# A change to a kernel

A Trainium2 kernel in raw Bass. Each change is traced through the code before it is run; then its result is given, and at the end why.

## The inputs

From the reference program:

~~~python
D_MODEL = 1024
BATCH = 1
SEQ = 256
DEPTH = 2
CHUNK = 64
Q_BLOCK = 128
EPS = 1e-6
MASK_VALUE = -1e30
TINY = 1e-30
H_A = 4
DK_A = D_MODEL // 16
DV_A = 2 * DK_A
ROT_DIM = DK_A // 4
ROPE_THETA = 500000.0
H_B = 4
DK_B = D_MODEL // 16
DV_B = D_MODEL // 16
C_WIDTH = D_MODEL // 4
CONV_WIDTH = 3
D_MIX = H_A * DV_A + H_B * DV_B + C_WIDTH
SPLIT_SIZES = (H_A * 2 * DK_A, H_A * 2 * DK_A, H_A * DV_A,
               H_B * DK_B, H_B * DK_B, H_B * DV_B, H_B * DV_B,
               C_WIDTH, C_WIDTH, C_WIDTH)
D_IN = H_A * (4 * DK_A + DV_A) + H_B * (2 * DK_B + 2 * DV_B) + 3 * C_WIDTH
N_GROUPS = 4
EXPERTS_PER_GROUP = 8
N_EXPERTS = N_GROUPS * EXPERTS_PER_GROUP
TOP_K_INNER = 2
D_EXPERT = D_MODEL // 2
MOE_BLOCK = 256
kernel_name = "hymba_style_hybrid_diffattn_hgrn2_shortconv_hmoe"
_drawn_inputs = setup_inputs
def setup_inputs(seed: int = 0) -> dict:
    key = jax.random.key(seed)
    ks = jax.random.split(key, 24)
    f32 = jnp.float32
    def nrm(k, shape, scale):
        return jax.random.normal(k, shape, f32) * scale
    def gain(k, shape):
        return 1.0 + 0.02 * jax.random.normal(k, shape, f32)
    x = jax.random.normal(ks[0], (BATCH, SEQ, D_MODEL), f32)
    offsets = jax.random.randint(ks[1], (BATCH, 1), 0, 64, dtype=jnp.int32) * CHUNK
    positions = (offsets + jnp.arange(SEQ, dtype=jnp.int32)[None, :]).astype(jnp.int32)
    return {
        "x": x,
        "positions": positions,
        "norm_mix_g": gain(ks[2], (DEPTH, D_MODEL)),
        "w_in": nrm(ks[3], (DEPTH, D_MODEL, D_IN), D_MODEL ** -0.5),
        "attn_q_norm_g": gain(ks[4], (DEPTH, DK_A)),
        "attn_k_norm_g": gain(ks[5], (DEPTH, DK_A)),
        "lambda_q1": nrm(ks[6], (DEPTH, DK_A), 0.1),
        "lambda_k1": nrm(ks[7], (DEPTH, DK_A), 0.1),
        "lambda_q2": nrm(ks[8], (DEPTH, DK_A), 0.1),
        "lambda_k2": nrm(ks[9], (DEPTH, DK_A), 0.1),
        "attn_subln_g": gain(ks[10], (DEPTH, DV_A)),
        "hgrn_lower_bounds": nrm(ks[11], (DEPTH, H_B * DK_B), 0.5),
        "hgrn_norm_g": gain(ks[12], (DEPTH, DV_B)),
        "conv_w": nrm(ks[13], (DEPTH, CONV_WIDTH, C_WIDTH), CONV_WIDTH ** -0.5),
        "w_out": nrm(ks[14], (DEPTH, D_MIX, D_MODEL), D_MIX ** -0.5),
        "norm_ffn_g": gain(ks[15], (DEPTH, D_MODEL)),
        "router_group_w": nrm(ks[16], (DEPTH, D_MODEL, N_GROUPS), D_MODEL ** -0.5),
        "router_group_b": nrm(ks[17], (DEPTH, N_GROUPS), 0.01),
        "router_expert_w": nrm(ks[18], (DEPTH, D_MODEL, N_EXPERTS), D_MODEL ** -0.5),
        "router_expert_b": nrm(ks[19], (DEPTH, N_EXPERTS), 0.01),
        "expert_w_gate": nrm(ks[20], (DEPTH, N_EXPERTS, D_MODEL, D_EXPERT), D_MODEL ** -0.5),
        "expert_w_up": nrm(ks[21], (DEPTH, N_EXPERTS, D_MODEL, D_EXPERT), D_MODEL ** -0.5),
        "expert_w_down": nrm(ks[22], (DEPTH, N_EXPERTS, D_EXPERT, D_MODEL), D_EXPERT ** -0.5),
    }
def setup_inputs(seed=0):
    import zlib
    import numpy as np
    out = dict(_drawn_inputs(seed))
    spreads = {}
    factors = {'attn_k_norm_g': 2.931,
     'hgrn_lower_bounds': 2.819,
     'hgrn_norm_g': 4.457,
     'router_group_b': 14.993,
     'router_expert_b': 10.726,
     'lambda_q2': 3.245,
     'attn_subln_g': 3.07,
     'norm_ffn_g': 3.719}
    for name, (base, spread) in spreads.items():
        noise = np.random.default_rng([zlib.crc32(name.encode()), seed]).standard_normal(out[name].shape)
        drawn = base * np.exp(spread * noise) if base else spread * noise
        out[name] = __import__('jax').numpy.asarray(drawn.astype(out[name].dtype))
    for name, factor in factors.items():
        out[name] = (out[name] * factor).astype(out[name].dtype)
    return out
~~~

## The kernel

This version passes the check below. Parts that the changes do not touch are left out, as marked.

~~~python
import math
from contextlib import ExitStack
import numpy as np
import concourse.bass as bass
from concourse import mybir
F32 = mybir.dt.float32
I32 = mybir.dt.int32
U32 = mybir.dt.uint32
ALU = mybir.AluOpType
ACT = mybir.ActivationFunctionType
AX = mybir.AxisListType.X
ds = bass.ds
# ... lines 13 to 20 stand in the diff
        self.sem, self.per, self.credit = sem, per, credit
    def after(self, turn, n):
        return turn * self.per + (n + self.credit)
class Chain:
    def __init__(self, signal, turn):
        self.own, self.turn, self.sem, self.n = signal, turn, signal.sem, 0
    def step(self):
        self.n += 1
        return self.sem
    def last(self):
        return self.own.after(self.turn, self.n)
    def end(self):
        assert self.n == self.own.per, (self.sem, self.n, self.own.per)
def hybrid_trunk(nc, a, out):
    DEPTH, D = a["norm_mix_g"].shape
    SEQ = a["x"].shape[1]
    D_IN = a["w_in"].shape[2]
    TI = SEQ // P
    KT = D // P
    DK = a["attn_q_norm_g"].shape[1]
    DV = a["attn_subln_g"].shape[1]
    HA = 4
    HC = 2 * HA
# ... lines 44 to 49 left out
    NE = a["router_expert_w"].shape[2]
# ... lines 51 to 55 left out
    CAP = 32
    UG = 4
    GROUPS = NE // UG
    MAXX = SEQ * NK // CAP
    R = 6
    AHEAD, IN_MAPS, IN_WORK, IN_HT = R, R + 1, R + 2, R + 3
    SLOT = 4096
# ... lines 63 to 65 left out
    ctx = ExitStack()
    with ctx:
        def sb(name, shape, dt=F32):
            return ctx.enter_context(nc.sbuf_tensor(name, shape, dt))
        def sig(name, per, credit=0):
            return Signal(ctx.enter_context(nc.semaphore(name)), per, credit)
# ... lines 72 to 76 left out
        ident = sb("ident", [P, P])
        before = sb("before", [P, P])
        ones = sb("ones", [P, P])
# ... lines 80 to 91 left out
        gmix = sb("gmix", [P, DEPTH, KT])
# ... lines 93 to 101 left out
        hg = work[:, 0:6, :]
# ... lines 103 to 109 left out
        G_, Q_, KEY_, D_, Z0_ = 0, 1, 2, 3, 4
# ... lines 111 to 114 left out
        bq, bf, aq, cbT, ccT, cxT = u[:, 0, :], u[:, 1, :], u[:, 2:6, :], u[:, 10, :], u[:, 11, :], u[:, 12, :]
# ... lines 116 to 120 left out
        ob = hg[:, Z0_, :]
# ... lines 122 to 131 stand in the diff
        rt, rt2, rt3 = u[:, 9, :], u[:, 10, :], u[:, 11, :]
# ... lines 133 to 153 left out
        ssq, rstd = col(0, 2), col(4, 2)
# ... lines 155 to 159 left out
        codes, gates = col(128, 4), col(132, 4)
        xcodes = col(304, 4)
# ... lines 162 to 172 left out
        expsum = col(248, 2)
# ... lines 174 to 180 stand in the diff
                    (c_cx, 256, 0)]
        WOUT = (1, 2)
        def slots_of(i):
            return (3, 4, 5) if i % 2 == 0 else (0, 1, 2)
        FIRST = [(3, 4, 5), (0, AHEAD, IN_MAPS), (1, 2, IN_WORK), (0, AHEAD, IN_MAPS)]
        def slot(s):
            if s == IN_MAPS:
                return maps[:, :, :].rearrange("p m n -> p (m n)")
            if s == IN_WORK:
                return work[:, 0:8, :].rearrange("p m n -> p (m n)")
            return ring[:, s, :]
        def down_tiles(s, half_in_ht=False):
            tiles = slot(s).rearrange("p (j n) -> p j n", j=4)
            early = hT[:, :, :].rearrange("p (j k) t -> p j (k t)", j=2)
            return [(early if half_in_ht and j < 2 else tiles)[:, j, :] for j in range(4)]
        def loads(s, i):
            if s == IN_HT:
# ... lines 198 to 215 stand in the diff
        qk_sq, qk_ok = sig("qk_sq", 2), sig("qk_ok", 2)
        qkt_ps, qkt_sb = sig("qkt_ps", 4), sig("qkt_sb", 4)
# ... lines 218 to 220 left out
        gate_sum, gate_rec, gate_ok = sig("gate_sum", 1), sig("gate_rec", 1), sig("gate_ok", 1)
# ... lines 222 to 228 stand in the diff
        top_e, exp_e, picks_ok = sig("top_e", 1), sig("exp_e", 1), sig("picks_ok", 1)
        rank_ps, routed = sig("rank_ps", 1), sig("routed", 1)
        class Experts:
            def __init__(self, t, full):
# ... lines 233 to 237 left out
                self.ye_ps, self.ye_act, self.ye_dve = sig(t + "ye_ps", 4, 2), sig(t + "ye_act", 4), sig(t + "ye_dve", 4)
# ... lines 239 to 249 stand in the diff
            e.wait_ge(routed.sem, routed.after(l, 1))
            settle(e)
# ... lines 252 to 259 stand in the diff
        def by_feature(name):
            return a[name].rearrange("l (p k) -> p l k", k=KT)
        @block.sync
        def _(e):
            def mixer_section(l, n):
                c0, width, s = SECTIONS[n]
# ... lines 266 to 275 stand in the diff
            mixer_section(0, 1)
            for n, name in enumerate(("lambda_q1", "lambda_k1", "lambda_q2", "lambda_k2")):
                e.dma_start(lamv[:, n, :, :], rows(name)).then_inc(params_in.sem, 16)
# ... lines 279 to 290 left out
            for l in range(DEPTH):
                w_out = a["w_out"][l:l + 1].rearrange("l (k p) n -> p (l k) n", k=KT)
                def part(full, s, ex, n):
                    if n < 2:
                        src = a[("expert_w_gate", "expert_w_up")[n]][l:l + 1, ds(ex, 1)].rearrange("l e (p k) n -> p (l e k n)", k=KT)
                        e.dma_start(slot(s), src).then_inc(full[s].sem, 16)
                    else:
                        src = a["expert_w_down"][l:l + 1, ds(ex, 1)].rearrange("l e (p j) n -> p (l e j) n", p=P)
                        e.dma_start(slot(s).rearrange("p (j n) -> p j n", j=4), src).then_inc(full[s].sem, 16)
# ... lines 300 to 302 left out
                def unit(full, S, turn, i, ex):
                    sg, su, sd = slots_of(i)
                    e.wait_ge(S.gu_ps.sem, S.gu_ps.after(turn, i - 1))
                    part(full, sg, ex, 0)
                    part(full, su, ex, 1)
                    e.wait_ge(S.ye_ps.sem, S.ye_ps.after(turn, i - 1))
                    part(full, sd, ex, 2)
# ... lines 310 to 357 left out
                count, prior = extra_groups(e, l)
                with e.If(count > 0):
                    with e.Fori(0, count) as t:
                        e.wait_ge(main.x_added.sem, main.x_added.after(l * GROUPS + GROUPS - 1, 0))
                        for i in range(UG):
                            ex = e.value_load(xinfo[0:1, l:l + 1, ds(t * UG + (2 + i), 1)], min_val=0, max_val=NE - 1)
# ... lines 364 to 386 stand in the diff
                    y, t = (v.rearrange("p (c t) -> p c t", c=2) for v in (cxT, tap))
                    G.tensor_tensor(y[:, :, back:SEQ], y[:, :, back:SEQ], t[:, :, 0:SEQ - back], ALU.add).then_inc(c.step(), 1)
# ... lines 389 to 439 left out
        def _(e):
# ... lines 441 to 445 left out
            def transposed_rows(i, rows):
                for half in range(2):
# ... lines 448 to 454 stand in the diff
                        for i in range(TI):
                            last = T.matmul(bank[half][:, k * P:k * P + P], h[:, i, 4 * half + k, :], sel[:, i, :],
# ... lines 457 to 465 stand in the diff
                        e.wait_ge(S.full[sg].sem, loaded(sg, i))
                        e.wait_ge(S.full[su].sem, loaded(su, i))
# ... lines 468 to 481 left out
                    early = order is OVERLAPPED and i == UG - 1
                    if early:
                        e.wait_ge(S.full[IN_HT].sem, loaded(IN_HT, i))
                    down = down_tiles(sd, early)
                    for j in range(4):
                        for q in range(4):
# ... lines 488 to 504 stand in the diff
                    return ring[:, s, 0:KT * width].rearrange("p (k n) -> p k n", k=KT)
# ... lines 506 to 510 left out
                def project_columns(W, b, pair):
                    for c in range(2):
                        for k in range(KT):
                            c0 = pair * 256 + c * P
                            last = T.matmul(bank[b][:, c * SEQ:c * SEQ + SEQ], W[:, k, c0:c0 + P], hT[:, k, :],
# ... lines 516 to 522 stand in the diff
                        left, right = hg[:, KEY_, :], hg[:, Q_, :]
# ... lines 524 to 566 left out
                e.wait_ge(ht_sb.sem, ht_sb.after(l, 4))
                if l == 0:
                    e.wait_ge(rows_in.sem, 32)
# ... lines 570 to 575 stand in the diff
                project_rows(W, 7, 1)
                proj_read(2)
                level(0)
                W = section(2)
# ... lines 580 to 700 left out
                def turn_loaded(g):
                    return lambda s, i: ring_full[s].after(l, 16 * (loads(s, UG - 1) + i // 2 - 1)) + g * 32
                with e.Fori(1, GROUPS - 1) as g:
                    experts(main, l * GROUPS + g, IN_TURN, slots_of, turn_loaded(g))
                count, prior = extra_groups(e, l)
                with e.If(count > 0):
# ... lines 707 to 719 stand in the diff
                        A(sil[i % 2], bank[GU_BANK[i % 2]][:, 0:P], ACT.Exp, scale=-1.0).then_inc(S.gu_exp.sem, 1)
                        continue
                    e.wait_ge(S.ye_ps.sem, S.ye_ps.after(turn, i + 1))
                    for q in range(2):
                        last = A(ye[CAP * i:CAP * i + CAP, 2 * P * q:2 * P * q + 2 * P], bank[5][CAP * q:CAP * q + CAP, 0:2 * P], ACT.Copy)
                    last.then_inc(S.ye_act.sem, 1)
            for l in range(DEPTH):
                def row_squares(n, i):
                    if n:
                        e.wait_ge(sums_ok.sem, sums_ok.after(l, n))
                    A(x_junk, x[:, i, :], ACT.Square, accum_out=ssq[:, i:i + 1]).then_inc(sums_ok.sem, 1)
# ... lines 731 to 737 stand in the diff
                    e.wait_ge(z_diff.sem, z_diff.after(l, n))
                    Z = hg[:, Z0_ + n % 2, :]
                    if n == 8:
# ... lines 741 to 743 left out
                        A(zv[:, :, 3, :], dv[:, :, 3, :], ACT.Exp).then_inc(z_exp.sem, 1)
                        return
                    zv, dv, gv = (t.rearrange("p (b o t) -> p b o t", o=2, t=LEVELS[n]) for t in (Z, hg[:, D_, :], hg[:, G_, :]))
# ... lines 747 to 753 stand in the diff
# ... lines 754 to 771 left out
                def oa_squares(i):
# ... lines 773 to 775 left out
                    for hd in range(HA):
# ... lines 777 to 787 stand in the diff
                    A(sinb[:, :, :], ang.rearrange("p (i n) -> p i n", i=TI), ACT.Sin)
# ... lines 789 to 798 stand in the diff
                A(hg[:, G_, :], hg[:, G_, :], ACT.Ln)
                A(hg[:, Z0_, :], hg[:, Z0_, :], ACT.Ln, scale=1.0 / LN_CUT).then_inc(hg_act.sem, 1)
# ... lines 801 to 819 left out
# ... lines 820 to 826 stand in the diff
                copy_out(11)
# ... lines 828 to 864 left out
                count, prior = extra_groups(e, l)
                with e.If(count > 0):
# ... lines 867 to 873 stand in the diff
            TT, TS, STT = V.tensor_tensor, V.tensor_scalar, V.scalar_tensor_tensor
# ... lines 875 to 902 left out
            def rotations():
# ... lines 904 to 927 left out
                TS(turn_n, angc, math.pi, -2 * math.pi, ALU.is_gt, ALU.mult).then_inc(prol.step(), 1)
                e.wait_ge(prol.sem, prol.last())
# ... lines 930 to 938 stand in the diff
                    TS(gat[:, i, :], iota[:, :], codes[:, i:i + 1], gates[:, i:i + 1], ALU.is_equal, ALU.mult).then_inc(c.step(), 1)
# ... lines 940 to 945 left out
# ... lines 946 to 952 stand in the diff
                for half in range(2):
# ... lines 954 to 959 stand in the diff
                        e.wait_ge(S.gu_exp.sem, S.gu_exp.after(turn, i + 1))
                        TS(r, sil[i % 2], 1.0, None, ALU.add).then_inc(c.step(), 1)
# ... lines 962 to 971 left out
                    e.wait_ge(S.ye_ps.sem, S.ye_ps.after(turn, i + 1))
# ... lines 973 to 983 stand in the diff
                    other = list(between)
                    m = sums.shape[1]
                    v, vh, w = rs_v[:, 0:m], rs_h[:, 0:m], rs_w[:, 0:m]
                    TS(v, sums, 1.0 / n, EPS, ALU.mult, ALU.add).then_inc(c.step(), 1)
                    TS(vh, sums, -0.5 / n, -0.5 * EPS, ALU.mult, ALU.add).then_inc(c.step(), 1)
                    if other:
                        other.pop(0)()
                    e.wait_ge(c.sem, c.last())
                    TS(dst.bitcast(I32), v.bitcast(I32), -0.5, float(0x5F3759DF), ALU.mult, ALU.add).then_inc(c.step(), 1)
                    for _ in range(3):
                        if other:
                            other.pop(0)()
                        e.wait_ge(c.sem, c.last())
                        TT(w, dst, dst, ALU.mult).then_inc(c.step(), 1)
                        e.wait_ge(c.sem, c.last())
                        TT(w, w, vh, ALU.mult).then_inc(c.step(), 1)
                        e.wait_ge(c.sem, c.last())
                        STT(dst, w, 1.5, dst, ALU.add, ALU.mult).then_inc(c.step(), 1)
                    e.wait_ge(c.sem, c.last())
                def normed(i):
                    return TS(h[:, i, :, :], x[:, i, :].rearrange("p (c k) -> p k c", k=KT), rstd[:, i:i + 1], None, ALU.mult)
                def take_transposed(n, gain):
                    i, half = n % 4 // 2, n % 2
                    e.wait_ge(ht_ps.sem, ht_ps.after(l, n + 1))
# ... lines 1008 to 1022 stand in the diff
                        xs = x[:, i, half * 512:half * 512 + 512]
                        TT(xs, bank[2 * i + half][:, :], xs, ALU.add).then_inc(x_mixed.sem, 1)
                def start_of_layer():
# ... lines 1026 to 1033 left out
                    TS(subs, table[:, l, 10:11], -1.0, 1.0, ALU.mult, ALU.add).then_inc(c.step(), 1)
                    e.wait_ge(c.sem, c.last())
# ... lines 1036 to 1046 stand in the diff
                    e.wait_ge(hg_act.sem, hg_act.after(l, 2))
# ... lines 1048 to 1170 left out
                def oa_finish(i):
# ... lines 1172 to 1175 left out
                    TT(v, bank[(5, 7)[i]][:, :].rearrange("p (h d) -> p h d", d=DV),
                       rs.unsqueeze(2).to_broadcast([P, HA, DV]), ALU.mult).then_inc(c.step(), 1)
                    e.wait_ge(c.sem, c.last())
# ... lines 1179 to 1185 stand in the diff
                start_of_layer()
# ... lines 1187 to 1306 left out
                def extra_units():
# ... lines 1308 to 1334 left out
                    TT(xsum[0:1, :], xsum[0:1, :], fgrp[0:1, 0:1], ALU.add).then_inc(routed.sem, 1)
# ... lines 1336 to 1351 stand in the diff
       "expert_w_gate", "expert_w_up", "expert_w_down"]
# ... lines 1353 to 1368 left out
~~~

## The check

Each version is built for the chip and then run in the instruction-level simulator with its race detector on. The run must end, and the outputs must be finite and agree with the reference within bounds. A version can fail by a data race, a semaphore race, a deadlock, NaN or inf, wrong values, a read of memory that it has not written, or a refusal by the build. The simulator fills memory that was never written with NaN and refuses most reads of bytes that still belong to an earlier tile.

## Change 1, to the kernel above

~~~diff
--- before.py
+++ after.py
@@ -13,8 +13,9 @@
 P = 128
 CONSTS = 47
 IDENT_MADE = 13
-DVE_M = 224
+DVE_M = 225
 DVE_G = 24
+DVE_LAST = 26
 POOL_M = 2
 class Signal:
     def __init__(self, sem, per, credit=0):
@@ -122,10 +123,13 @@
         egate = hg[:, D_, :]
         xg = u[:, 2:4, :].rearrange("p a (k c) -> p (a k) c", c=P)
         ye = u[:, 4:6, :].rearrange("p a n -> p (a n)")
+        ye_last = u[:, 10, 0:2 * P]
         sel = u[:, 6, 0:TI * P].rearrange("p (i c) -> p i c", i=TI)
         gat = u[:, 6, TI * P:2 * TI * P].rearrange("p (i c) -> p i c", i=TI)
         gtmp = u[:, 7, 0:TI * P].rearrange("p (i c) -> p i c", i=TI)
         gatT = u[:, 7, TI * P:2 * TI * P]
+        spread, spreadT = gtmp, u[:, 7, 0:TI * P]
+        gat_both = u[:, 7, :]
         sil, silr, actv = ([u[:, b, n * P:n * P + P] for b in (8, 12)] for n in range(3))
         actT = [u[:, b, 3 * P:4 * P] for b in (8, 12)]
         smf = sm[:, :, :].rearrange("p m n -> p (m n)")
@@ -174,7 +178,10 @@
         warm = col(250, 1)
         rs_v, rs_h, rs_w = col(256, 16), col(272, 16), col(288, 16)
         subgl = sb("subgl", [P, DV])
-        bank = [ctx.enter_context(nc.psum_tensor(f"bank{i}", [P, 512], F32)) for i in range(8)]
+        rstd_row = sb("rstd_row", [P, SEQ])
+        diag = hg[:, Q_, 0:TI * P].rearrange("p (i t) -> p i t", i=TI)
+        psum = ctx.enter_context(nc.psum_tensor("psum", [P, 8, 512], F32))
+        bank = [psum[:, i, :] for i in range(8)]
         c_aq, c_ak, c_av, c_bq, c_bi, c_cb, c_cx = 0, 512, 1024, 1536, 2048, 2560, 3072
         assert c_cx + CW == D_IN
         SECTIONS = [(c_bq, 512, 3), (c_aq, 512, 4), (c_ak, 512, 5), (c_av, 512, 0), (c_bi, 512, 1), (c_cb, 512, 2),
@@ -198,18 +205,23 @@
                 return 1
             before = sum(s == at for _, _, at in SECTIONS) + sum(s == at for at in WOUT)
             return before + sum(s in FIRST[at] for at in range(i + 1))
-        x_in, pos_in, rows_in, out_done = sig("x_in", 0), sig("pos_in", 0), sig("rows_in", 0), sig("out_done", 0)
+        x_in = [sig(f"x_in{i}", 0) for i in range(TI)]
+        pos_in, rows_in, out_done = sig("pos_in", 0), sig("rows_in", 0), sig("out_done", 0)
         const_ok = sig("const_ok", CONSTS)
         settled = sig("settled", 0)
         dve_p = sig("dve_p", 0)
         pro_dve, pro_act, pro_pe = sig("pro_dve", 3), sig("pro_act", 0), sig("pro_pe", 0)
         gain_in, params_in, router_in = sig("gain_in", 0), sig("params_in", 0), sig("router_in", 0)
-        ring_full = [sig(f"ring_full{s}", 16 * (loads(s, UG - 1) + (2 * (GROUPS - 1) if s < R else 0)))
+        ring_full = [sig(f"ring_full{s}", 16 * (loads(s, UG - 1) + (2 * (GROUPS - 1) if s < R else 0) - (s in slots_of(UG - 1)[1:])))
                      for s in range(R + 4)]
+        up_half = [sig(f"up_half{n}", 16) for n in range(2)]
+        down_half = [sig(f"down_half{n}", 16) for n in range(2)]
+        gate_ps, tail_ps, tail_added = sig("gate_ps", 1), sig("tail_ps", TI), sig("tail_added", TI)
         xring_full = [sig(f"xring_full{i}", 32) for i in range(R)]
         dve_m = sig("dve_m", DVE_M)
-        sums_ok, h_ok, ht_ps, ht_sb = sig("sums_ok", 4), sig("h_ok", 4), sig("ht_ps", 8), sig("ht_sb", 8)
-        proj_ps, proj_sb = sig("proj_ps", 13), sig("proj_sb", 13)
+        sums_ok, h_ok, ht_ps, ht_sb = sig("sums_ok", 4), sig("h_ok", 2), sig("ht_ps", 8), sig("ht_sb", 8)
+        rstd_ok, row_ps, row_sb = sig("rstd_ok", 1), sig("row_ps", 1), sig("row_sb", 1)
+        proj_ps, cols_sb, proj_sb = sig("proj_ps", 13), sig("cols_sb", 2), sig("proj_sb", 11)
         hg_dve, hg_act, hg_qk = sig("hg_dve", 2), sig("hg_act", 3), sig("hg_qk", 1)
         z_diff, z_exp, z_ok = sig("z_diff", 8), sig("z_exp", 8), sig("z_ok", 8)
         lev_ps, lev_sb = sig("lev_ps", 9), sig("lev_sb", 9)
@@ -222,7 +234,7 @@
         gate_exp, ob_ps, ob_sq = sig("gate_exp", 1), sig("ob_ps", 1), sig("ob_sq", 1)
         ob_ok, obt_ps, obt_sb = sig("ob_ok", 1), sig("obt_ps", 1), sig("obt_sb", 1)
         pool_m = sig("pool_m", POOL_M)
-        conv_in, taps_ok = sig("conv_in", 1), sig("taps_ok", 1)
+        conv_scaled, conv_in, taps_ok = sig("conv_scaled", 3), sig("conv_in", 1), sig("taps_ok", 1)
         conv_ok, lam_sum, lam_exp = sig("conv_ok", 1), sig("lam_sum", 1), sig("lam_exp", 1)
         op_ps, x_mixed = sig("op_ps", 4), sig("x_mixed", 4)
         log_ps, top_g, exp_g = sig("log_ps", 1), sig("top_g", 1), sig("exp_g", 1)
@@ -239,11 +251,13 @@
                 self.scat_ps, self.x_added = sig(t + "scat_ps", 4), sig(t + "x_added", 4, 1)
                 self.full = full
         main = Experts("m_", ring_full)
+        last_dve = sig("last_dve", DVE_LAST)
         extra = Experts("x_", xring_full)
         block = ctx.enter_context(nc.Block())
         IN_TURN = [(part, i) for i in range(UG) for part in ("up", "down")]
         OVERLAPPED = [("up", 0), ("up", 1), ("down", 0), ("up", 2), ("down", 1), ("up", 3), ("down", 2), ("down", 3)]
         GU_BANK = (4, 6)
+        LAST_GU = (6, 7)
         def settle(e):
             e.sem_inc(settled.sem, 1)
         def extra_groups(e, l):
@@ -252,8 +266,11 @@
             count = e.value_load(xinfo[0:1, l:l + 1, 0:1], min_val=0, max_val=MAXX // UG)
             prior = e.value_load(xinfo[0:1, l:l + 1, 1:2], min_val=0, max_val=DEPTH * MAXX // UG)
             return count, prior
-        def layer_sums(e, l):
-            e.wait_ge(main.x_added.sem, main.x_added.after(l * GROUPS + GROUPS, 0))
+        def stream_ready(e, l, i):
+            if l == 0:
+                e.wait_ge(x_in[i].sem, 16)
+            else:
+                e.wait_ge(tail_added.sem, tail_added.after(l - 1, i + 1))
         def rows(name):
             n = DEPTH * a[name].shape[1]
             return a[name].rearrange("l n -> (l n)").unsqueeze(0).to_broadcast([P, n]).rearrange("p (l n) -> p l n", l=DEPTH)
@@ -266,10 +283,12 @@
                 w_in = a["w_in"][l:l + 1].rearrange("l (p k) n -> p (l k) n", k=KT)
                 e.dma_start(ring[:, s, 0:KT * width].rearrange("p (k n) -> p k n", k=KT),
                             w_in[:, :, c0:c0 + width]).then_inc(ring_full[s].sem, 16)
+            rows_of = [a["x"][0][i * P:i * P + P] for i in range(TI)]
+            e.dma_start(x[:, 0, :], rows_of[0]).then_inc(x_in[0].sem, 16)
+            e.dma_start(x[:, 1, :], rows_of[1]).then_inc(x_in[1].sem, 16)
+            e.dma_start(gmix[:, :, :], by_feature("norm_mix_g")).then_inc(gain_in.sem, 16)
             e.dma_start(pos_i[:, :], a["positions"][0].rearrange("(i p) -> p i", p=P),
                         allow_slow_non_contiguous=True).then_inc(pos_in.sem, 16)
-            e.dma_start(gmix[:, :, :], by_feature("norm_mix_g")).then_inc(gain_in.sem, 16)
-            e.dma_start(x[:, :, :], a["x"][0].rearrange("(i p) d -> p i d", p=P)).then_inc(x_in.sem, 16)
             mixer_section(0, 0)
             e.dma_start(prow[0:DEPTH * HP, :], a["hgrn_lower_bounds"].rearrange("l (h p) -> (l h) p", p=P)).then_inc(rows_in.sem, 16)
             e.dma_start(prow[DEPTH * HP:DEPTH * 8, :], a["conv_w"].rearrange("l j (c p) -> (l j c) p", p=P)).then_inc(rows_in.sem, 16)
@@ -364,23 +383,47 @@
                             unit(xring_full, extra, prior + t, i, ex)
                         e.wait_ge(extra.x_added.sem, extra.x_added.after(prior + t, 4))
                         settle(e)
-                for i in range(UG):
-                    unit(ring_full, main, l * GROUPS + GROUPS - 1, i, (GROUPS - 1) * UG + i)
-            layer_sums(e, DEPTH - 1)
-            e.dma_start(out[0].rearrange("(i p) d -> p i d", p=P), x[:, :, :]).then_inc(out_done.sem, 16)
-            e.wait_ge(out_done.sem, 16)
+                last = l * GROUPS + GROUPS - 1
+                for i in range(UG - 1):
+                    unit(ring_full, main, last, i, (GROUPS - 1) * UG + i)
+                sg, su, sd = slots_of(UG - 1)
+                e.wait_ge(main.gu_ps.sem, main.gu_ps.after(last, UG - 2))
+                part(ring_full, sg, NE - 1, 0)
+                w_up = a["expert_w_up"][l:l + 1, NE - 1:NE].rearrange("l e (p k) n -> p (l e k n)", k=KT)
+                for half in range(2):
+                    c = slice(half * SLOT // 2, half * SLOT // 2 + SLOT // 2)
+                    e.dma_start(slot(su)[:, c], w_up[:, c]).then_inc(up_half[half].sem, 16)
+                e.wait_ge(main.ye_ps.sem, main.ye_ps.after(last, UG - 2))
+                w_down = a["expert_w_down"][l:l + 1, NE - 1:NE].rearrange("l e (p j) n -> p (l e j n)", p=P)
+                for half in range(2):
+                    c = slice(half * SLOT // 2, half * SLOT // 2 + SLOT // 2)
+                    e.dma_start(slot(sd)[:, c], w_down[:, c]).then_inc(down_half[half].sem, 16)
+            for i in range(TI):
+                stream_ready(e, DEPTH, i)
+                e.dma_start(out[0][i * P:i * P + P], x[:, i, :]).then_inc(out_done.sem, 16)
+            e.wait_ge(out_done.sem, 16 * TI)
         @block.gpsimd
         def _(e):
             def gates_and_convolution(e, l):
                 c = Chain(pool_m, l)
                 G = nc.gpsimd
                 e.wait_ge(gate_exp.sem, gate_exp.after(l, 1))
+                e.wait_ge(row_sb.sem, row_sb.after(l, 1))
                 settle(e)
                 G.tensor_scalar(egate, egate, 1.0, None, ALU.add).then_inc(gate_sum.sem, 1)
                 e.wait_ge(gate_rec.sem, gate_rec.after(l, 1))
                 gview = egate.rearrange("p (i n) -> p i n", i=TI)
                 G.tensor_tensor(gview, gview, bib[:, :, HB * DB:2 * HB * DB], ALU.mult).then_inc(gate_ok.sem, 1)
-                e.wait_ge(proj_sb.sem, proj_sb.after(l, 13))
+                by_token = rstd_row[:, :].unsqueeze(1).to_broadcast([P, 2, SEQ])
+                for n, t in enumerate((cbT, ccT)):
+                    v = t.rearrange("p (c t) -> p c t", c=2)
+                    e.wait_ge(proj_sb.sem, proj_sb.after(l, 9 + n))
+                    G.tensor_tensor(v, v, by_token, ALU.mult).then_inc(conv_scaled.sem, 1)
+                e.wait_ge(conv_scaled.sem, conv_scaled.after(l, 2))
+                v = ccT.rearrange("p (c t) -> p c t", c=2)
+                G.tensor_tensor(v, v, by_token, ALU.mult).then_inc(conv_scaled.sem, 1)
+                e.wait_ge(proj_sb.sem, proj_sb.after(l, 11))
+                e.wait_ge(conv_scaled.sem, conv_scaled.after(l, 3))
                 G.tensor_tensor(ccT, ccT, cxT, ALU.mult).then_inc(conv_in.sem, 1)
                 e.wait_ge(taps_ok.sem, taps_ok.after(l, 1))
                 for back, tap in ((1, bq), (2, bf)):
@@ -448,7 +491,7 @@
                     for k in range(4):
                         last = T.transpose(bank[2 * i + half][:, k * P:k * P + P], rows[:, 4 * half + k, :], ident[:, :])
                     last.then_inc(ht_ps.sem, 1)
-            def experts(S, turn, order, slots_of, loaded):
+            def gathered(S, turn, spread_too=False):
                 e.wait_ge(S.sel_ok.sem, S.sel_ok.after(turn, 1))
                 for half in range(2):
                     for k in range(4):
@@ -457,9 +500,68 @@
                                             start=(i == 0), stop=(i == TI - 1))
                     last.then_inc(S.gath_ps.sem, 1)
                 e.wait_ge(S.gat_ok.sem, S.gat_ok.after(turn, 1))
-                for i in range(TI):
-                    last = T.transpose(bank[2][:, i * P:i * P + P], gat[:, i, :], ident[:, :])
+                if spread_too:
+                    for i in range(TI):
+                        T.transpose(bank[2][:, i * P:i * P + P], spread[:, i, :], ident[:, :])
+                for i in range(TI):
+                    last = T.transpose(bank[2][:, (TI + i) * P:(TI + i) * P + P], gat[:, i, :], ident[:, :])
                 last.then_inc(S.gat_ps.sem, 1)
+            def last_experts(l, turn, loaded):
+                S = main
+                gathered(S, turn, True)
+                expert_units(S, turn, IN_TURN[0:2 * (UG - 1)], slots_of, loaded)
+                i = UG - 1
+                sg, su, sd = slots_of(i)
+                W = [slot(n).rearrange("p (k n) -> p k n", k=KT) for n in (sg, su)]
+                def half_up(part, ks):
+                    for k in ks:
+                        for j in range(4):
+                            last = T.matmul(bank[LAST_GU[part]][CAP * j:CAP * j + CAP, 0:P],
+                                            xg[:, k, CAP * i:CAP * i + CAP], W[part][:, k, P * j:P * j + P],
+                                            start=(k == 0), stop=(k == KT - 1))
+                    return last
+                e.wait_ge(ring_full[sg].sem, loaded(sg, i))
+                half_up(0, range(KT)).then_inc(gate_ps.sem, 1)
+                e.wait_ge(S.gat_sb.sem, S.gat_sb.after(turn, 1))
+                e.wait_ge(S.ye_act.sem, S.ye_act.after(turn, UG - 1))
+                e.wait_ge(S.ye_dve.sem, S.ye_dve.after(turn, UG - 1))
+                early = CAP * (UG - 1)
+                for n in range(4):
+                    T.matmul(bank[n][:, :], gatT[0:early, n // 2 * P:n // 2 * P + P], ye[0:early, n % 2 * 512:n % 2 * 512 + 512],
+                             start=True, stop=True).then_inc(S.scat_ps.sem, 1)
+                e.wait_ge(up_half[0].sem, up_half[0].after(l, 16))
+                half_up(1, range(0, 4))
+                e.wait_ge(up_half[1].sem, up_half[1].after(l, 16))
+                half_up(1, range(4, KT)).then_inc(S.gu_ps.sem, 1)
+                e.wait_ge(S.act_ok.sem, S.act_ok.after(turn, UG))
+                down = down_tiles(sd)
+                for j in range(4):
+                    if j % 2 == 0:
+                        e.wait_ge(down_half[j // 2].sem, down_half[j // 2].after(l, 16))
+                    for q in range(4):
+                        last = T.matmul(bank[5][CAP * q:CAP * q + CAP, 0:2 * P], actT[i % 2][:, CAP * j:CAP * j + CAP],
+                                        down[j][:, 2 * P * q:2 * P * q + 2 * P], start=(j == 0), stop=(j == 3))
+                last.then_inc(S.ye_ps.sem, 1)
+                e.wait_ge(S.x_added.sem, S.x_added.after(turn, 4))
+                e.wait_ge(S.ye_act.sem, S.ye_act.after(turn, UG))
+                e.wait_ge(S.ye_dve.sem, S.ye_dve.after(turn, UG))
+                for t in range(TI):
+                    for q in range(4):
+                        rows = slice(CAP * q, CAP * q + CAP)
+                        last = T.matmul(bank[4 * t + q][:, 0:2 * P], spreadT[rows, t * P:t * P + P], ye_last[rows, :],
+                                        start=True, stop=True)
+                    last.then_inc(tail_ps.sem, 1)
+            def experts(S, turn, order, slots_of, loaded):
+                gathered(S, turn)
+                expert_units(S, turn, order, slots_of, loaded)
+                e.wait_ge(S.gat_sb.sem, S.gat_sb.after(turn, 1))
+                e.wait_ge(S.ye_act.sem, S.ye_act.after(turn, 4))
+                e.wait_ge(S.ye_dve.sem, S.ye_dve.after(turn, 4))
+                for n in range(4):
+                    i, half = n // 2, n % 2
+                    T.matmul(bank[(6, 7, 0, 1)[n]][:, :], gatT[:, i * P:i * P + P], ye[:, half * 512:half * 512 + 512],
+                             start=True, stop=True).then_inc(S.scat_ps.sem, 1)
+            def expert_units(S, turn, order, slots_of, loaded):
                 for part, i in order:
                     sg, su, sd = slots_of(i)
                     if part == "up":
@@ -488,17 +590,10 @@
                             last = T.matmul(bank[5][CAP * q:CAP * q + CAP, 0:2 * P], actT[i % 2][:, CAP * j:CAP * j + CAP],
                                             down[j][:, 2 * P * q:2 * P * q + 2 * P], start=(j == 0), stop=(j == 3))
                     last.then_inc(S.ye_ps.sem, 1)
-                e.wait_ge(S.gat_sb.sem, S.gat_sb.after(turn, 1))
-                e.wait_ge(S.ye_act.sem, S.ye_act.after(turn, 4))
-                e.wait_ge(S.ye_dve.sem, S.ye_dve.after(turn, 4))
-                for n in range(4):
-                    i, half = n // 2, n % 2
-                    T.matmul(bank[(6, 7, 0, 1)[n]][:, :], gatT[:, i * P:i * P + P], ye[:, half * 512:half * 512 + 512],
-                             start=True, stop=True).then_inc(S.scat_ps.sem, 1)
             for l in range(DEPTH):
                 for i in range(TI):
-                    e.wait_ge(h_ok.sem, h_ok.after(l, i + 1))
-                    transposed_rows(i, h[:, i, :, :])
+                    stream_ready(e, l, i)
+                    transposed_rows(i, x[:, i, :].rearrange("p (c k) -> p k c", k=KT))
                 def section(n):
                     c0, width, s = SECTIONS[n]
                     e.wait_ge(ring_full[s].sem, ring_full[s].after(l, 32 if n == 6 else 16))
@@ -516,7 +611,10 @@
                                             start=(k == 0), stop=(k == KT - 1))
                     last.then_inc(proj_ps.sem, 1)
                 def proj_read(n):
-                    e.wait_ge(proj_sb.sem, proj_sb.after(l, n))
+                    if n <= 2:
+                        e.wait_ge(cols_sb.sem, cols_sb.after(l, n))
+                    else:
+                        e.wait_ge(proj_sb.sem, proj_sb.after(l, n - 2))
                 def level(n):
                     if n == 0:
                         e.wait_ge(hg_qk.sem, hg_qk.after(l, 1))
@@ -570,6 +668,10 @@
                     T.transpose(bank[0][:, 0:DEPTH * 8], prow[:, :], ident[0:DEPTH * 8, 0:DEPTH * 8]).then_inc(pro_pe.sem, 1)
                 W = section(0)
                 project_columns(W, 4, 0)
+                e.wait_ge(rstd_ok.sem, rstd_ok.after(l, 1))
+                for i in range(TI):
+                    last = T.matmul(bank[3][:, i * P:i * P + P], ones[:, :], diag[:, i, :], start=True, stop=True)
+                last.then_inc(row_ps.sem, 1)
                 project_columns(W, 5, 1)
                 W = section(1)
                 project_rows(W, 6, 0)
@@ -707,13 +809,24 @@
                     with e.Fori(0, count) as t:
                         e.wait_ge(main.x_added.sem, main.x_added.after(l * GROUPS + GROUPS - 1, 0))
                         experts(extra, prior + t, IN_TURN, slots_of, lambda s, i: xring_full[s].after(prior + t, 16 * (i // 2 + 1)))
-                experts(main, l * GROUPS + GROUPS - 1, IN_TURN, slots_of, turn_loaded(GROUPS - 1))
+                last_experts(l, l * GROUPS + GROUPS - 1, turn_loaded(GROUPS - 1))
         @block.scalar
         def _(e):
             A = nc.scalar.activation
             def experts(S, turn, order):
                 e.wait_ge(S.gat_ps.sem, S.gat_ps.after(turn, 1))
-                A(gatT, bank[2][:, 0:TI * P], ACT.Copy).then_inc(S.gat_sb.sem, 1)
+                A(gatT, bank[2][:, TI * P:2 * TI * P], ACT.Copy).then_inc(S.gat_sb.sem, 1)
+                expert_units(S, turn, order)
+            def last_experts(l, turn):
+                S, i = main, UG - 1
+                e.wait_ge(S.gat_ps.sem, S.gat_ps.after(turn, 1))
+                A(gat_both, bank[2][:, :], ACT.Copy).then_inc(S.gat_sb.sem, 1)
+                expert_units(S, turn, IN_TURN[0:2 * (UG - 1)])
+                e.wait_ge(gate_ps.sem, gate_ps.after(l, 1))
+                A(sil[i % 2], bank[LAST_GU[0]][:, 0:P], ACT.Exp, scale=-1.0).then_inc(S.gu_exp.sem, 1)
+                e.wait_ge(S.ye_ps.sem, S.ye_ps.after(turn, UG))
+                A(ye_last[:, 0:P], bank[5][:, 0:P], ACT.Copy).then_inc(S.ye_act.sem, 1)
+            def expert_units(S, turn, order):
                 for part, i in order:
                     if part == "up":
                         e.wait_ge(S.gu_ps.sem, S.gu_ps.after(turn, i + 1))
@@ -731,7 +844,10 @@
                 def copy_out(n):
                     b = (4, 5, 6, 7, 0, 1, 2, 3, 0, 1, 0, 1, 6)[n - 1]
                     e.wait_ge(proj_ps.sem, proj_ps.after(l, n))
-                    A(u[:, n - 1, :], bank[b][:, :], ACT.Copy).then_inc(proj_sb.sem, 1)
+                    if n <= 10:
+                        A(u[:, n - 1, :], bank[b][:, :], ACT.Copy, scale=rstd[:, (n - 1) % TI:(n - 1) % TI + 1]).then_inc(proj_sb.sem, 1)
+                    else:
+                        A(u[:, n - 1, :], bank[b][:, :], ACT.Copy).then_inc(proj_sb.sem, 1)
                 def decays(n):
                     if n >= 3:
                         e.wait_ge(lev_ps.sem, lev_ps.after(l, n - 1))
@@ -747,7 +863,7 @@
                     A(zv[:, :, 0, :], dv[:, :, 0, :], ACT.Exp, scale=-1.0)
                     A(zv[:, :, 1, :], (gv if LEVELS[n] == CHUNK else dv)[:, :, 1, :], ACT.Exp).then_inc(z_exp.sem, 1)
                 def qk_squares(i):
-                    e.wait_ge(proj_sb.sem, proj_sb.after(l, 5 + i))
+                    e.wait_ge(proj_sb.sem, proj_sb.after(l, 3 + i))
                     if i:
                         e.wait_ge(qk_ok.sem, qk_ok.after(l, 1))
                     A(smf[:, 0:2 * 512].rearrange("p (j n) -> p j n", j=2), qk[:, :, i, :], ACT.Square).then_inc(qk_sq.sem, 1)
@@ -777,11 +893,8 @@
                         last = A(oa_junk[:, hd, :], bank[(5, 7)[i]][:, hd * DV:hd * DV + DV], ACT.Square,
                                  accum_out=oa_ms[:, 4 * i + hd:4 * i + hd + 1])
                     last.then_inc(oa_sq.sem, 1)
-                if l:
-                    layer_sums(e, l - 1)
-                else:
-                    e.wait_ge(x_in.sem, 16)
-                for i in range(TI):
+                for i in range(TI):
+                    stream_ready(e, l, i)
                     row_squares(i, i)
                 if l == 0:
                     e.wait_ge(pro_dve.sem, 1)
@@ -789,10 +902,10 @@
                     A(cosb[:, :, :], angc.rearrange("p (i n) -> p i n", i=TI), ACT.Sin).then_inc(pro_act.sem, 1)
                     e.wait_ge(pro_dve.sem, 3)
                     A(lbt, lbt, ACT.Exp).then_inc(pro_act.sem, 1)
-                copy_out(1)
-                e.wait_ge(proj_sb.sem, proj_sb.after(l, 1))
+                e.wait_ge(row_ps.sem, row_ps.after(l, 1))
+                A(rstd_row[:, :], bank[3][:, 0:SEQ], ACT.Copy).then_inc(row_sb.sem, 1)
+                e.wait_ge(cols_sb.sem, cols_sb.after(l, 1))
                 A(hg[:, Z0_, :], bq, ACT.Exp, scale=-1.0).then_inc(hg_act.sem, 1)
-                copy_out(2)
                 e.wait_ge(hg_dve.sem, hg_dve.after(l, 1))
                 A(hg[:, Z0_ + 1, :], hg[:, D_, :], ACT.Exp, scale=-1.0).then_inc(hg_act.sem, 1)
                 e.wait_ge(hg_dve.sem, hg_dve.after(l, 2))
@@ -820,7 +933,7 @@
                 qkt_out(1)
                 copy_out(10)
                 decays(8)
-                e.wait_ge(proj_sb.sem, proj_sb.after(l, 10))
+                e.wait_ge(proj_sb.sem, proj_sb.after(l, 8))
                 e.wait_ge(z_exp.sem, z_exp.after(l, 8))
                 A(egate.rearrange("p (i n) -> p i n", i=TI), bib[:, :, HB * DB:2 * HB * DB], ACT.Exp, scale=-1.0).then_inc(gate_exp.sem, 1)
                 softmax_exp(0)
@@ -867,7 +980,7 @@
                     with e.Fori(0, count) as t:
                         e.wait_ge(main.x_added.sem, main.x_added.after(l * GROUPS + GROUPS - 1, 0))
                         experts(extra, prior + t, IN_TURN)
-                experts(main, l * GROUPS + GROUPS - 1, IN_TURN)
+                last_experts(l, l * GROUPS + GROUPS - 1)
         @block.vector
         def _(e):
             V = nc.vector
@@ -930,9 +1043,47 @@
                 TT(angc, angc, turn_n, ALU.add).then_inc(prol.step(), 1)
                 e.wait_ge(prol.sem, prol.last())
                 TS(angc, angc, PI, -PI, ALU.min, ALU.max).then_inc(prologue.step(), 1)
-            def experts(S, turn, order, codes, meanwhile=None):
-                c = Chain(S.dve, turn)
-                e.wait_ge(c.sem, c.last())
+            def experts(S, turn, order, codes, l, chain_turn, meanwhile=None):
+                c = Chain(S.dve, chain_turn)
+                e.wait_ge(c.sem, c.last())
+                gathered(S, turn, codes, l, c, meanwhile)
+                expert_units(S, turn, order, c)
+                for n in range(4):
+                    e.wait_ge(S.scat_ps.sem, S.scat_ps.after(turn, n + 1))
+                    xs = x[:, n // 2, n % 2 * 512:n % 2 * 512 + 512]
+                    TT(xs, bank[(6, 7, 0, 1)[n]][:, :], xs, ALU.add).then_inc(S.x_added.sem, 1)
+                c.end()
+            def last_experts(l, turn):
+                S, i, c = main, UG - 1, Chain(last_dve, l)
+                e.wait_ge(main.dve.sem, main.dve.after(l * (GROUPS - 1) + GROUPS - 2, DVE_G))
+                gathered(S, turn, codes, l, c, None, True)
+                expert_units(S, turn, IN_TURN[0:2 * (UG - 1)], c)
+                (gate, up), r = (bank[b][:, 0:P] for b in LAST_GU), silr[i % 2]
+                e.wait_ge(S.gu_exp.sem, S.gu_exp.after(turn, UG))
+                TS(r, sil[i % 2], 1.0, None, ALU.add).then_inc(c.step(), 1)
+                e.wait_ge(c.sem, c.last())
+                V.reciprocal(r, r).then_inc(c.step(), 1)
+                e.wait_ge(c.sem, c.last())
+                TT(r, gate, r, ALU.mult).then_inc(c.step(), 1)
+                for n in range(4):
+                    e.wait_ge(S.scat_ps.sem, S.scat_ps.after(turn, n + 1))
+                    xs = x[:, n // 2, n % 2 * 512:n % 2 * 512 + 512]
+                    TT(xs, bank[n][:, :], xs, ALU.add).then_inc(S.x_added.sem, 1)
+                e.wait_ge(S.gu_ps.sem, S.gu_ps.after(turn, UG))
+                e.wait_ge(c.sem, c.last())
+                TT(actv[i % 2], up, r, ALU.mult).then_inc(c.step(), 1)
+                e.wait_ge(c.sem, c.last())
+                V.transpose(actT[i % 2].rearrange("p (j c) -> p j c", j=4),
+                            actv[i % 2].rearrange("p (r j) -> p j r", j=4)).then_inc(S.act_ok.sem, 1)
+                e.wait_ge(S.ye_ps.sem, S.ye_ps.after(turn, UG))
+                V.tensor_copy(ye_last[:, P:2 * P], bank[5][:, P:2 * P]).then_inc(S.ye_dve.sem, 1)
+                e.wait_ge(S.x_added.sem, S.x_added.after(turn, 4))
+                for t in range(TI):
+                    e.wait_ge(tail_ps.sem, tail_ps.after(l, t + 1))
+                    xs = x[:, t, :].rearrange("p (q n) -> p q n", q=4)
+                    TT(xs, psum[:, 4 * t:4 * t + 4, 0:2 * P], xs, ALU.add).then_inc(tail_added.sem, 1)
+                c.end()
+            def gathered(S, turn, codes, l, c, meanwhile=None, spread_too=False):
                 for i in range(TI):
                     TS(sel[:, i, :], iota[:, :], codes[:, i:i + 1], None, ALU.is_equal).then_inc(c.step(), 1)
                 for i in range(TI):
@@ -946,7 +1097,15 @@
                 for i in range(TI):
                     TS(gtmp[:, i, :], iota[:, :], codes[:, TI + i:TI + i + 1], gates[:, TI + i:TI + i + 1], ALU.is_equal, ALU.mult).then_inc(c.step(), 1)
                 e.wait_ge(c.sem, c.last())
-                TT(gat, gat, gtmp, ALU.add).then_inc(S.gat_ok.sem, 1)
+                if spread_too:
+                    TT(gat, gat, gtmp, ALU.add).then_inc(c.step(), 1)
+                    e.wait_ge(c.sem, c.last())
+                    for i in range(TI):
+                        last = V.tensor_copy(spread[:, i, :].rearrange("p (q s) -> p q s", q=4),
+                                             gat[:, i, CAP * (UG - 1):CAP * UG].unsqueeze(1).to_broadcast([P, 4, CAP]))
+                        last.then_inc(S.gat_ok.sem if i else c.step(), 1)
+                else:
+                    TT(gat, gat, gtmp, ALU.add).then_inc(S.gat_ok.sem, 1)
                 TS(codes, codes, -float(UG * CAP), None, ALU.add).then_inc(c.step(), 1)
                 if meanwhile:
                     meanwhile()
@@ -954,6 +1113,7 @@
                     e.wait_ge(S.gath_ps.sem, S.gath_ps.after(turn, half + 1))
                     TT(xg[:, 4 * half:4 * half + 4, :], bank[half][:, :].rearrange("p (k c) -> p k c", k=4),
                        gffn[:, l, 4 * half:4 * half + 4].unsqueeze(2).to_broadcast([P, 4, P]), ALU.mult).then_inc(S.xg_ok.sem, 1)
+            def expert_units(S, turn, order, c):
                 for part, i in order:
                     if part == "up":
                         gu, r = bank[GU_BANK[i % 2]], silr[i % 2]
@@ -973,11 +1133,6 @@
                     for q in range(2, 4):
                         last = V.tensor_copy(ye[CAP * i:CAP * i + CAP, 2 * P * q:2 * P * q + 2 * P], bank[5][CAP * q:CAP * q + CAP, 0:2 * P])
                     last.then_inc(S.ye_dve.sem, 1)
-                for n in range(4):
-                    e.wait_ge(S.scat_ps.sem, S.scat_ps.after(turn, n + 1))
-                    xs = x[:, n // 2, n % 2 * 512:n % 2 * 512 + 512]
-                    TT(xs, bank[(6, 7, 0, 1)[n]][:, :], xs, ALU.add).then_inc(S.x_added.sem, 1)
-                c.end()
             for l in range(DEPTH):
                 c = Chain(dve_m, l)
                 def rsqrt(dst, sums, n, between=()):
@@ -1008,15 +1163,20 @@
                     TT(hT[:, 4 * half:4 * half + 4, i * P:i * P + P], bank[n % 4][:, :].rearrange("p (k c) -> p k c", k=4),
                        gain[:, l, 4 * half:4 * half + 4].unsqueeze(2).to_broadcast([P, 4, P]), ALU.mult).then_inc(ht_sb.sem, 1)
                 def mixer_norm():
-                    e.wait_ge(sums_ok.sem, sums_ok.after(l, 2))
-                    rsqrt(rstd, ssq, D)
-                    for i in range(TI):
-                        normed(i).then_inc(h_ok.sem, 1)
                     if l == 0:
                         e.wait_ge(gain_in.sem, 16)
                     for n in range(4):
                         take_transposed(n, gmix)
+                    e.wait_ge(sums_ok.sem, sums_ok.after(l, 2))
+                    rsqrt(rstd, ssq, D)
+                    for i in range(TI):
+                        last = TS(diag[:, i, :], ident[:, :], rstd[:, i:i + 1], None, ALU.mult)
+                        last.then_inc(rstd_ok.sem if i else c.step(), 1)
                     V.memset(sT, 0.0).then_inc(c.step(), 1)
+                def take_columns(n, dst):
+                    e.wait_ge(proj_ps.sem, proj_ps.after(l, n))
+                    TT(dst.rearrange("p (c t) -> p c t", c=2), bank[3 + n][:, :].rearrange("p (c t) -> p c t", c=2),
+                       rstd_row[:, :].unsqueeze(1).to_broadcast([P, 2, SEQ]), ALU.mult).then_inc(cols_sb.sem, 1)
                 def residual(i):
                     for half in range(2):
                         e.wait_ge(op_ps.sem, op_ps.after(l, 2 * i + half + 1))
@@ -1036,11 +1196,14 @@
                     TS(subgl[:, :], subg[:, l, :], subs, None, ALU.mult).then_inc(c.step(), 1)
                 def hgrn_inputs():
                     G, Q, K, Dt, A0, A1 = (hg[:, n, :] for n in range(6))
+                    e.wait_ge(row_sb.sem, row_sb.after(l, 1))
+                    take_columns(1, bq)
                     e.wait_ge(hg_act.sem, hg_act.after(l, 1))
                     TS(A0, A0, 1.0, None, ALU.add).then_inc(c.step(), 1)
                     e.wait_ge(c.sem, c.last())
                     V.reciprocal(A0, A0).then_inc(c.step(), 1)
-                    e.wait_ge(proj_sb.sem, proj_sb.after(l, 2))
+                    take_columns(2, bf)
+                    e.wait_ge(cols_sb.sem, cols_sb.after(l, 2))
                     TS(Dt, bf, -80.0, None, ALU.max).then_inc(hg_dve.sem, 1)
                     e.wait_ge(c.sem, c.last())
                     TT(Q, bq, A0, ALU.mult).then_inc(c.step(), 1)
@@ -1179,7 +1342,6 @@
                     TT(v, v, subgl[:, :].unsqueeze(1).to_broadcast([P, HA, DV]), ALU.mult).then_inc(oa_ok.sem, 1)
                 if l == 0:
                     rotations()
-                    e.wait_ge(x_in.sem, 16)
                 mixer_norm()
                 if l == 0:
                     lower_bounds()
@@ -1336,16 +1498,16 @@
                     e.wait_ge(c.sem, c.last())
                     TT(xcodes, base4, full4, ALU.add).then_inc(c.step(), 1)
                 e.wait_ge(c.sem, c.last())
-                experts(main, l * GROUPS, OVERLAPPED, codes, extra_units)
+                experts(main, l * GROUPS, OVERLAPPED, codes, l, l * (GROUPS - 1), extra_units)
                 c.end()
                 e.wait_ge(c.sem, c.last())
                 with e.Fori(1, GROUPS - 1) as g:
-                    experts(main, l * GROUPS + g, IN_TURN, codes)
+                    experts(main, l * GROUPS + g, IN_TURN, codes, l, l * (GROUPS - 1) + g)
                 count, prior = extra_groups(e, l)
                 with e.If(count > 0):
                     with e.Fori(0, count) as t:
-                        experts(extra, prior + t, IN_TURN, xcodes)
-                experts(main, l * GROUPS + GROUPS - 1, IN_TURN, codes)
+                        experts(extra, prior + t, IN_TURN, xcodes, l, prior + t)
+                last_experts(l, l * GROUPS + GROUPS - 1)
 INS = ["x", "positions", "norm_mix_g", "w_in", "attn_q_norm_g", "attn_k_norm_g", "lambda_q1", "lambda_k1",
        "lambda_q2", "lambda_k2", "attn_subln_g", "hgrn_lower_bounds", "hgrn_norm_g", "conv_w", "w_out",
        "norm_ffn_g", "router_group_w", "router_group_b", "router_expert_w", "router_expert_b",
~~~

### Trace

1. Hunks in order.
- Constants: `DVE_M` 224→225, new `DVE_LAST = 26`.
- Views: `ye_last` in u[10], `spread`/`spreadT`/`gat_both` in u[7], `diag` in hg[Q_].
- Memory: new `rstd_row`; the eight banks become views of one `psum`.
- Semaphores: per-tile `x_in`, `up_half`, `down_half`, `gate_ps`, `tail_ps`, `tail_added`, `rstd_ok`, `row_ps`, `row_sb`, `cols_sb`, `conv_scaled`, `last_dve`. `h_ok` goes 4→2, `proj_sb` 13→11, `ring_full` of slots 1 and 2 loses 16.
- Sync: x in two DMAs, last expert's up and down in halves, output in two.
- Pool: scales cbT once and ccT twice.
- PE: transposes raw x, makes an rstd row in bank 3, splits `experts`, adds `last_experts`.
- ACT: copies scaled by rstd, `last_experts`.
- DVE: `take_columns`, diag, `gathered`, `last_experts`.

2. Is delayed normalisation the same arithmetic? hT now holds raw x times gain. Outputs 3 to 10 have tokens on partitions; `scale=rstd[:, (n - 1) % TI ...]` gives column 0 for n=3 and 1 for n=4, which is the row tile. Outputs 1, 2 and 11 to 13 have tokens on the free axis. `ones.T @ diag` gives out[m,t] = rstd[t] on every partition. bq and bf get it in `take_columns` from banks 4 and 5, the banks of projections 1 and 2. cbT gets one factor; ccT gets two and cxT none, so the product ccT*cxT is right.

3. `proj_sb` counts. Copies 3 to 13 give 11. Pool waits 9, 10, 11 for copies 11, 12, 13, which write u[10], u[11], u[12]. `proj_read(n)` subtracts 2 above n=2 and uses `cols_sb` up to 2. `qk_squares(i)` 5+i becomes 3+i; the egate wait 10 becomes 8. All agree. `conv_scaled` runs 1, 2, wait 2, 3, wait 3, so the double scaling of ccT is ordered.

4. Bank 3 and diag. DVE reads bank 3 for transpose 3 before it raises `rstd_ok`, and PE waits for that before the row matmuls. ACT reads bank 3 and raises `row_sb`; DVE waits for it before `take_columns(1)`; `proj_read(2)` then holds PE before `level(0)`. The overwrite of Q in `TT(Q, bq, A0, ...)` also follows `row_sb`, so diag has been read. The first diag write carries only `c.step()`, but the second, on the same FIFO engine, carries `rstd_ok`. One more chain step makes 225.

5. Is there a startup cycle in layer 0? ACT squares x after `x_in`, then waits `pro_dve` 1 and 3 before `row_ps`. DVE's mixer_norm waits for PE's transposes, ACT's squares and, in layer 0, `gain_in`. `lower_bounds` follows it, needing the prow transpose that PE issues before section(0). No cycle appears in printed lines.

6. `h_ok` now gets no mixer increment, and per is 2. Any wait of the FFN on it would be in left-out lines; its form cannot be decided here. A form counted from the layer's start as 3 and 4 would hang; one counted back from the next layer would hold. The printed lines show only that the mixer producer and mixer wait both went.

7. DVE counts in the last turn. A full turn has 24. Four printed-style steps per unit leave 8 for gathering. The last turn has 8, plus the gat sum and first spread copy (10), three units (22), then add, reciprocal, gate product, up product (26). main.dve runs GROUPS-1 turns a layer; its callers pass l*7 + g, and the final wait, after(7l+6, 24), is (7l+7)*24 plus the credit. It matches.

8. Per-turn signals in the last turn. gu_ps 3+1, gu_exp 3+1, act_ok 4, ye_ps 4, ye_act 4, ye_dve 4, scat_ps 4, x_added 4. All keep their periods.

9. Ring counts. For i=3, slots are (0,1,2). Slot 0 waits 16*loads + 224, its full period. Slots 1 and 2 at i=1 wait 16*(loads-1) + 224, exactly the reduced period. up_half's 2048 elements are k=0..3 of 512; down_half's are j=0,1 of 1024. Each half has its own semaphore, so partial completions cannot mix.

10. spread. `TT(gat, gat, gtmp)` steps and is waited for before spread overwrites gtmp. Transposes fill bank 2: spread at 0:256, gat at 256:512. ACT copies all into u[7] after `gat_ps`, so PE has finished reading spread. spreadT rows 32q+s hold gate 96+s. ye_last rows 32q+s hold output columns 256q. The tail lands in banks 4t+q, and `psum[:, 4 * t:4 * t + 4, 0:2 * P]` lines up with x viewed as four blocks of 256.

11. Banks in the tail. Banks 0 to 3: PE waits x_added 4, after DVE's reads. Bank 5: ye_act and ye_dve at UG. Banks 6 and 7: act_ok UG follows both reads. Bank 4 was last unit 2's, released by its act_ok. The four row tiles write four different banks, which respects the Trainium skill's PSUM page, where different row tiles may not share a bank at once. In layer 1, transposes to banks 0 and 1 wait tail_added 1, those to 2 and 3 wait 2.

12. Bank 5's reading: ACT reads `bank[5][:, 0:P]` and DVE reads `bank[5][:, P:2 * P]`, both released by the same ye_ps. The earlier split was by partition, 0-63 and 64-127; this one shares every quadrant. The Trainium skill's PSUM page says two engines on one bank and quadrant collide on the chip, reads against reads included. No printed wait separates the two. The bytes are disjoint and only read, so this is no byte-level race; it matters only if the check models read-read bank access.

13. The last ye and x. Scatter of rows 0:96 waits ye counts 3, which follow units 0 to 2. The x additions are ordered: PE waits x_added 4 before the tail, DVE waits it before adding. Layer 1's ACT and PE read x[i] after tail_added i+1. ACT then writes `x_junk` while tail t=1 may still read u[7] and u[10]; where x_junk lies is left out. The position of `ang` against diag is left out too, as are the waits for `ones`.

14. Legality. The DVE additions have one PSUM input each. Pool operands are SBUF. A [P,1] scale on a Copy is a normal ACTIVATE operand. rstd_row adds 1 KiB per partition; the total cannot be formed.

15. Weighing. All printed counters close. The riskiest new access is the shared read of bank 5, whose re-use is closed by `e.wait_ge(S.ye_dve.sem, S.ye_dve.after(turn, UG))`, with read-read collision left as the main doubt. Next come a possible unseen h_ok wait (a hang) and unseen aliases (a race). No printed line forces a failure, so a pass is the forecast, with moderate confidence.

Verdict before the run: it passes the check (chance of passing: 62 in 100).

### Result

The version failed with a data race.

~~~text
PsumBankConflict: PSUM bank conflict (core 0): Activation READ(psum) and the earlier DVE READ(psum) both use PSUM bank 5, partitions 0-31, and nothing orders them: the earlier instruction is DVE instruction #669 and engine Activation is only synchronized with DVE instructions through #668.
Prior Instruction I-5505 : DVE TensorCopy wait:S[m_ye_ps]>=34 out=[dt.float32@work_set+8320:[[9728, 128], [1, 128]]] in=[dt.float32@psum_set+2688:[[4096, 128], [1, 128]]]  update:S[m_ye_dve]++1
Current Instruction I-4143 : ACT Activation wait:S[m_ye_ps]>=34 out=[dt.float32@work_set+8192:[[9728, 128], [1, 128]]] in=[dt.float32@psum_set+2560:[[4096, 128], [1, 128]], 0, 1, 0] func=ActivationFunctionType.Copy  update:S[m_ye_act]++1
~~~

## Trying a fix

Step 12 found this. The Activation read at `psum_set+2560` and the DVE read at `psum_set+2688` are two adjacent 128-column blocks of bank 5, each over 128 partitions, released by `m_ye_ps>=34`. A repair must give the engines separate quadrants, as the earlier units' copies do.

~~~diff
--- before.py
+++ after.py
@@ -826,5 +826,5 @@
                 A(sil[i % 2], bank[LAST_GU[0]][:, 0:P], ACT.Exp, scale=-1.0).then_inc(S.gu_exp.sem, 1)
                 e.wait_ge(S.ye_ps.sem, S.ye_ps.after(turn, UG))
-                A(ye_last[:, 0:P], bank[5][:, 0:P], ACT.Copy).then_inc(S.ye_act.sem, 1)
+                A(ye_last[0:2 * CAP, :], bank[5][0:2 * CAP, 0:2 * P], ACT.Copy).then_inc(S.ye_act.sem, 1)
             def expert_units(S, turn, order):
                 for part, i in order:
@@ -1077,5 +1077,5 @@
                             actv[i % 2].rearrange("p (r j) -> p j r", j=4)).then_inc(S.act_ok.sem, 1)
                 e.wait_ge(S.ye_ps.sem, S.ye_ps.after(turn, UG))
-                V.tensor_copy(ye_last[:, P:2 * P], bank[5][:, P:2 * P]).then_inc(S.ye_dve.sem, 1)
+                V.tensor_copy(ye_last[2 * CAP:4 * CAP, :], bank[5][2 * CAP:4 * CAP, 0:2 * P]).then_inc(S.ye_dve.sem, 1)
                 e.wait_ge(S.x_added.sem, S.x_added.after(turn, 4))
                 for t in range(TI):
~~~

Activation now reads partitions 0-63 and DVE 64-127, so no quadrant of bank 5 is shared, and the two copies still fill all 128 by 256 elements of `ye_last`. Each engine keeps one increment, so every count and PE's two waits stand. No space is added. The remaining risk lies after this point: the tail beside layer 1's first squares into `x_junk`, whose place is left out, and values at the end. A pass is more likely than not. Chance of passing: 75 in 100.

The patched version passed the check.

The run confirms that with ACT on partitions 0-63 and DVE on 64-127 the check finds no further fault, layer 1 included; the patched version was not run on a chip. The patch cures the fault. The sentence before the patch that a repair must give the engines separate quadrants was too strict: a wait that orders the two column copies would also remove the conflict. With the row split the two reads stay free to overlap and no wait is added; of the change only the column split of this one copy is given up. The forecast's doubt about `x_junk` rested on a left-out line; the check reported no race there.

## Why change 1 failed

The rule that decides the case is on the Trainium skill's PSUM page: two engines may not access one bank and 32-partition quadrant at once, a read against a read included, even where the bytes are disjoint. Before the change, the row split in the unit copies kept ACT and DVE in different quadrants.

A chip would likely be harmed (not run): the page reports `PSUM_COLLISION` on 20 of 20 executes for such reads in overlapping streams, mostly with wrong data.

The trace in hindsight. Step 12 is the one that went wrong. It found the pair, the shared quadrants and the missing order, and recalled the collision rule, then set it aside because "it matters only if the check models read-read bank access". The check's text does not say whether its race detector models PSUM banks; the result shows that it does, and the rule cited makes no exception for reads.

Printed evidence pointed the same way: `expert_units` splits bank 5 by rows, with DVE on `range(2, 4)` and ACT on `range(2)`, which protected the earlier units.

Step 15 rightly named `e.wait_ge(S.ye_dve.sem, S.ye_dve.after(turn, UG))` for the re-use of bank 5; that wait holds back PE's later use and does not order ACT against DVE. Its statement that "No printed line forces a failure" was false: the two printed copies out of bank 5 force this one.

The doubts about `h_ok` and about aliases concern lines that the patch leaves alone, and the patched version neither hung nor raced in the check. The counts recomputed in steps 3, 7 and 9 hold.

To carry over. When a change moves a two-engine evacuation of a PSUM bank from a partition split to a column split, compare bank and 32-partition quadrant rather than bytes. Where the two engines share both, require an order between them even if both only read.
